# A change to a kernel

A Trainium2 kernel in Tile. Each change is traced through the code before it is run; then its result is given, and at the end why.

## The inputs

From the reference program:

~~~python
D_MODEL = 1024
BATCH = 1
SEQ = 1024
DEPTH = 1
DEC_BATCH = 1
DEC_SEQ = 1024
PAST_LEN = 128
HEAD_DIM = 64
N_HEADS_A = D_MODEL // (2 * HEAD_DIM)
N_HEADS_B = D_MODEL // (2 * HEAD_DIM)
N_KV_B = N_HEADS_B // 4
WIDTH_A = N_HEADS_A * HEAD_DIM
WIDTH_B = N_HEADS_B * HEAD_DIM
MIX_WIDTH = WIDTH_A + WIDTH_B
KV_WIDTH_B = N_KV_B * HEAD_DIM
IN_COLS = 3 * WIDTH_A + WIDTH_B + 2 * KV_WIDTH_B
IN_SPLITS = (WIDTH_A, 2 * WIDTH_A, 3 * WIDTH_A, 3 * WIDTH_A + WIDTH_B, 3 * WIDTH_A + WIDTH_B + KV_WIDTH_B)
DILATED_PATTERNS = ((128, 1), (512, 4), (2048, 16))
N_MEM = 256
N_HEADS_MEM = 4
HEAD_DIM_MEM = D_MODEL // N_HEADS_MEM
D_FF = 2816
CONV_W = 3
GRID_W = 64
ROPE_THETA = 10000.0
Q_BLOCK = 128
LN_EPS = 1e-5
RMS_EPS = 1e-6
kernel_name = 'hybrid_dilated_axial_gqa_encoder'
_first_inputs = setup_inputs
_narrow_inputs = setup_inputs
~~~

The reference program's inputs, by name, type and shape:

~~~text
x_prompt: float32 [1, 1024, 1024]
x_sample: float32 [1, 1024, 1024]
mem_prompt: float32 [1, 256, 1024]
mem_sample: float32 [1, 256, 1024]
w_in: float32 [1, 1024, 2304]
q_norm_g: float32 [1, 64]
k_norm_g: float32 [1, 64]
out_norm_a: float32 [1, 512]
out_norm_b: float32 [1, 512]
w_o: float32 [1, 1024, 1024]
ln1_g: float32 [1, 1024]
ln1_b: float32 [1, 1024]
wc_q: float32 [1, 1024, 1024]
wc_k: float32 [1, 1024, 1024]
wc_v: float32 [1, 1024, 1024]
wc_o: float32 [1, 1024, 1024]
ln2_g: float32 [1, 1024]
ln2_b: float32 [1, 1024]
w_up: float32 [1, 1024, 5632]
conv_w: float32 [1, 3, 2816]
conv_b: float32 [1, 2816]
w_down: float32 [1, 2816, 1024]
ln3_g: float32 [1, 1024]
ln3_b: float32 [1, 1024]
~~~

## The kernel

This version passes the check below. Parts that the changes do not touch are left out, as marked.

~~~python
import itertools
import math
from contextlib import ExitStack
import numpy as np
import concourse.bass as bass
import concourse.tile as tile
from concourse import mybir
F32 = mybir.dt.float32
F32R = mybir.dt.float32r
AF = mybir.ActivationFunctionType
ALU = mybir.AluOpType
X = mybir.AxisListType.X
D = 1024
T = 1024
NT = 8
NMEM = 256
DFF = 2816
NFF = DFF // 128
ALPHA = 2.0 ** 0.25
# ... lines 20 to 26 left out
def shape_constants():
    f = np.float32
    pos = np.arange(T)
# ... lines 30 to 38 left out
    ident = np.eye(128, dtype=f)
# ... lines 40 to 42 left out
    phase = np.where(cnt == 0, f(BIG), np.where(cnt == 1, f(0), -ln2)).astype(f)
    phase = phase.reshape(2, 128, 256).transpose(1, 0, 2)
    band = np.zeros((128, 3, 256), f)
    for j, (i, t0) in enumerate(((0, 0), (1, 64), (7, 768))):
        tq = 128 * i + np.arange(128)[:, None]
        m, rl = np.divmod(np.arange(256)[None, :], 64)
        r, l = np.divmod(rl, 16)
        tk = t0 + 64 * m + 4 * l + r
        band[:, j] = np.where(np.abs(tq - tk) <= 64, f(0), f(BIG))
    return {
        "tabs": np.ascontiguousarray(tabs.reshape(NT, 128, 8, 64).transpose(1, 0, 2, 3)),
        "ident": ident,
        "phase": np.ascontiguousarray(phase),
        "band": np.ascontiguousarray(band),
    }
def bcast_rows(ap, n):
    return bass.AP(tensor=ap.tensor, offset=ap.offset, ap=[[0, 128], [1, n]])
class Trunk:
    def __init__(self, ctx, tc, a, taps=None):
        self.ctx, self.tc, self.nc, self.a = ctx, tc, tc.nc, a
        self.taps = taps or {}
        nc = self.nc
        P = lambda name, bufs=1, **k: ctx.enter_context(tc.tile_pool(name=name, bufs=bufs, **k))
        self.dram = P("dram", 1, space=bass.MemoryType.DRAM)
        self.const = P("const")
        self.resid = P("resid", 2, side="right")
        self.raw = P("raw", 3, side="right")
        self.small = P("small", 4, side="right")
        self.psum = P("psum", 2, space=bass.MemoryType.PSUM)
        self.flip = 0
    def pA(self):
        return self.psum.tile([128, 1024], F32, name="pS")
    def pT(self):
        return self.psum.tile([128, 512], F32, name="pT")
    def pO(self):
        return self.psum.tile([128, 512], F32, name="pO")
    def pB(self):
        self.flip ^= 1
        return self.pT() if self.flip else self.pO()
    def copy(self, out, in_, scale=None):
        if scale is None:
            self.nc.scalar.activation(out, in_, AF.Copy)
        else:
            self.nc.scalar.activation(out, in_, AF.Copy, scale=scale)
    def split(self, hi, lo, src):
        self.copy(hi, src)
        self.dve_mark = self.nc.vector.tensor_sub(lo, src, hi.bitcast(F32))
    def wsplit(self, hi, lo, raw, act=False, dve=False):
        nc = self.nc
        if act:
            self.copy(hi, raw)
        else:
            nc.gpsimd.tensor_scalar(hi, raw, 1.0, 0.0, op0=ALU.mult, op1=ALU.add)
        return (nc.vector if dve else nc.gpsimd).tensor_sub(lo, raw, hi.bitcast(F32))
    def mm3(self, out, sh, sl, mh, ml, start, stop):
        mm = self.nc.tensor.matmul
        mm(out, sh, mh, start=start, stop=False)
        mm(out, sh, ml, start=False, stop=False)
        mm(out, sl, mh, start=False, stop=stop)
    def dma(self, out, in_, more=False):
        with ExitStack() as es:
            for i in ([self.sp_last] if self.sp_last else []) + ([self.hold.pop(0)] if self.hold and not more else []):
                es.enter_context(self.tc.issue_after(i.ins))
            self.sp_last = self.nc.sync.dma_start(out, in_)
    def rpow(self, out, ms, _=None):
        self.nc.gpsimd.tensor_tensor(out, ms, self.neghalf[:, :1].to_broadcast(list(ms.shape)), op=ALU.pow)
    def constants(self):
        nc, a, const = self.nc, self.a, self.const
        self.ident = const.tile([128, 128], F32, name="ident")
        nc.scalar.dma_start(self.ident, a["ident"])
        self.neghalf = const.tile([128, 1], F32, name="neghalf")
        nc.vector.memset(self.neghalf, -0.5)
    def conv_constants(self):
        nc, a, const = self.nc, self.a, self.const
        cw = const.tile([128, 128], F32, name="cw")
        nc.vector.memset(cw, 0.0)
        for j in range(3):
            nc.sync.dma_start(cw[j * NFF:(j + 1) * NFF], a["conv_w"][0, j].rearrange("(f c) -> f c", c=128))
        nc.sync.dma_start(cw[3 * NFF:4 * NFF], a["conv_b"][0].rearrange("(f c) -> f c", c=128))
        p = self.pB()
        nc.tensor.transpose(p[:, :128], cw, self.ident)
        self.cwt = const.tile([128, 4, NFF], F32, name="cwt")
        nc.vector.tensor_copy(self.cwt.rearrange("p j f -> p (j f)"), p[:, :4 * NFF])
    def mem_in(self, xl):
        nc, a = self.nc, self.a
        mm = [self.resid.tile([128, 2, 2, 2, 512], F32R, name="mT", tag="res") for _ in range(2)]
        self.mT = mT = [mm[i // 2][:, i % 2] for i in range(4)]
        for i in range(4):
            m = xl.tile([128, 2, 512], F32, name="xt")
            nc.sync.dma_start(m, a["memT"][:, 2 * i:2 * i + 2])
            self.split(mT[i][:, :, 0], mT[i][:, :, 1], m)
    def cross_prep(self, G, U):
        nc, a, tc = self.nc, self.a, self.tc
        with ExitStack() as es:
            P = lambda name, bufs, side="left": es.enter_context(
                tc.tile_pool(name=name, bufs=bufs, side=side, reuse_waits="tile"))
            ev = P("cev", 8)
            wp = [P(f"cwp{i}", 1) for i in range(4)]
            kp = P("ckt", 6)
# ... lines 142 to 144 left out
            def colblock(w, dt):
                r = self.raw.tile([128, 8, 128], F32, name="raw")
                nc.sync.dma_start(r, a[w][0].rearrange("(k p) c -> p k c", p=128)[:, :, dt * 128:(dt + 1) * 128])
                return r
            def proj(w, dt, scale):
                r = colblock(w, dt)
                t = next(wp).tile([128, 2, 8, 128], F32R, name="wcs")
                self.wsplit(t[:, 0], t[:, 1], r)
                p = self.pB()
                for k in range(8):
                    mk = mT[k // 2]
                    self.mm3(p, t[:, 0, k], t[:, 1, k], mk[:, k % 2, 0], mk[:, k % 2, 1], k == 0, k == 7)
                o = kp.tile([128, 2, 512], F32R, name="kvT")
                self.copy(o[:, 0], p, scale)
                nc.vector.scalar_tensor_tensor(o[:, 1], p, scale, o[:, 0].bitcast(F32),
                                               op0=ALU.mult, op1=ALU.subtract)
                return o
            for h in range(4):
                kt, wq = [], []
                for d in range(2):
                    dt = 2 * h + d
                    kt.append(proj("wc_k", dt, -0.0625))
                    r = self.raw.tile([128, D], F32, name="raw")
                    self.marks.append(nc.sync.dma_start(r, a["wc_qT"][dt * 128:(dt + 1) * 128]))
                    t = next(wp).tile([128, 2, 1024], F32R, name="wcs")
                    self.split(t[:, 0], t[:, 1], r)
                    wq.append(t)
                for k in range(8):
                    p = self.pB()
                    c = slice(k * 128, k * 128 + 128)
                    for d in range(2):
                        self.mm3(p, wq[d][:, 0, c], wq[d][:, 1, c], kt[d][:, 0], kt[d][:, 1], d == 0, d == 1)
                    o = ev.tile([128, 512], F32, name="gev", tag="cev")
                    if k % 2:
                        self.copy(o, p)
                    else:
                        nc.vector.tensor_copy(o, p)
                    cs = slice((h % 2) * 256, (h % 2) * 256 + 256)
                    for g in range(2):
                        nc.sync.dma_start(G[g][h // 2, k, :, cs], o[:, g * 256:(g + 1) * 256])
            for h in range(4):
                vt, wo = [], []
                for d in range(2):
                    dt = 2 * h + d
                    vt.append(proj("wc_v", dt, 1.0))
                    r = self.raw.tile([128, D], F32, name="raw")
                    self.marks.append(nc.sync.dma_start(r, a["wc_o"][0, dt * 128:(dt + 1) * 128]))
                    t = next(wp).tile([128, 2, 1024], F32R, name="wcs")
                    self.wsplit(t[:, 0], t[:, 1], r)
                    wo.append(t)
                for g in range(2):
                    for mt in range(2):
                        c = slice(g * 256 + mt * 128, g * 256 + mt * 128 + 128)
                        for n in range(2):
                            ns = slice(n * 512, n * 512 + 512)
                            p = self.pB()
                            for d in range(2):
                                self.mm3(p, vt[d][:, 0, c], vt[d][:, 1, c],
                                         wo[d][:, 0, ns], wo[d][:, 1, ns], d == 0, d == 1)
                            o = ev.tile([128, 512], F32, name="uev", tag="cev")
                            if n:
                                self.copy(o, p)
                            else:
                                nc.vector.tensor_copy(o, p)
                            self.last_out = nc.sync.dma_start(U[g][n, h * 2 + mt], o)
    def transpose_to(self, t8, k0, src, n):
        nc = self.nc
        p = self.pA()
        for k in range(n):
            nc.tensor.transpose(p[:, k * 128:(k + 1) * 128], src[:, k * 128:(k + 1) * 128], self.ident)
        v = p[:, :n * 128].rearrange("p (k c) -> p k c", k=n)
        self.split(t8[:, 0, k0:k0 + n], t8[:, 1, k0:k0 + n], v)
    def wload(self, src, n=512, fast=0, kps=range(4), after=None, tiles=None):
        out = []
        for kp in kps:
            r = self.raw.tile([128, 2, n], F32, name="raw")
            with self.tc.issue_after(after.ins) if after else ExitStack():
                self.w_dma = self.nc.sync.dma_start(r, src(kp))
            t = tiles[kp] if tiles else self.wts.tile([128, 2, 2, n], F32R, name="wts")
            self.wsplit(t[:, :, 0], t[:, :, 1], r, fast > 0, fast > 1 or (fast == 1 and kp % 2 == 0))
            out.append(t)
        return out
    def gemm(self, out, t8, w, ks=range(8)):
        for k in ks:
            wk = w[k // 2]
            self.mm3(out, t8[:, 0, k], t8[:, 1, k], wk[:, k % 2, 0], wk[:, k % 2, 1], k == 0, k == 7)
    def phase_in(self, g, S, tabd):
# ... lines 232 to 234 left out
        es = ExitStack()
        P = lambda name, bufs=1, side="right": es.enter_context(
            self.tc.tile_pool(name=name, bufs=bufs, side=side, reuse_waits="tile"))
        xl, tabp, wk, vs, t1p = P("xl", 2, "left"), P("tabs"), P("rope", 2), P("vs", 3), P("t1p", 4)
        xT = []
        def x_in(ct):
            xt = xl.tile([128, 8, 128], F32, name="xt")
            t8 = self.t8.tile([128, 2, 8, 128], F32R, name="t8")
            n = 2 if g == 0 and ct == 0 else 1
            for j in range(n):
                k = slice(j * 8 // n, (j + 1) * 8 // n)
                nc.sync.dma_start(xt[:, k], xd[ct, :, k])
                if g == 0 and ct in (1, 3):
                    self.wsplit(t8[:, 0, k], t8[:, 1, k], xt[:, k])
                else:
                    self.split(t8[:, 0, k], t8[:, 1, k], xt[:, k])
            xT.append(t8)
        tabs = tabp.tile([128, NT, 8, 64], F32, name="tabs")
        def load_tabs():
# ... lines 254 to 256 left out
            with self.tc.issue_after(self.w_dma.ins):
                for j in range(0, NT, 2):
                    nc.sync.dma_start(tabs[:, j:j + 2], a["tabs"][:, j:j + 2])
            for q, gn in ((0, "q_norm_g"), (1, "k_norm_g")):
# ... lines 261 to 263 left out
                nc.gpsimd.tensor_mul(c, c, gt[:, None, :].to_broadcast([128, NT, 64]))
# ... lines 265 to 271 left out
        def rope(p, nh, ct, tab, half):
            nb = 64 // (2 * half)
            pv = p.rearrange("p (h b s e) -> p h b s e", h=nh, b=nb, s=2)
            t1 = t1p.tile([128, 512], F32, name="t1")[:, :nh * 64]
            t2 = wk.tile([128, 512], F32, name="t2")[:, :nh * 64]
# ... lines 277 to 279 left out
            tv = t2.rearrange("p (h b s e) -> p h b s e", h=nh, b=nb, s=2)
# ... lines 281 to 287 left out
        def headnorm(p, t1, nh):
            sq = wk.tile([128, 512], F32, name="t2")[:, :nh * 64]
# ... lines 290 to 294 left out
            tv = t1.rearrange("p (h e) -> p h e", h=nh)
            nc.gpsimd.tensor_mul(tv, tv, ss[:, :, None].to_broadcast([128, nh, 64]))
        def va_out(p, ct):
            v = t1p.tile([128, 512], F32, name="t1")
# ... lines 299 to 306 left out
        def qk_out(t1, n, dst, ct, perm):
# ... lines 308 to 312 left out
            if perm:
                p = p.rearrange("p (k l r) -> p k l r", l=16, r=4)
                hi, lo = [v[:, l].rearrange("p k (m r l) -> p (k m) l r", m=2, r=4) for l in range(2)]
            else:
                p = p.rearrange("p (k c) -> p k c", k=n)
                hi, lo = v[:, 0], v[:, 1]
# ... lines 319 to 321 left out
        todo = []
        for ch in range(5):
# ... lines 324 to 329 left out
            first = []
            if ch == 0:
# ... lines 332 to 339 left out
                if g == 0:
                    first = [self.pB() for _ in range(4)]
# ... lines 342 to 345 left out
                w4 = self.resid.tile([128, 4, 2, 2, 256], F32R, name="res")
# ... lines 347 to 349 left out
            for ct in range(NT):
# ... lines 351 to 361 left out
                elif ch == 3:
                    t1 = rope(p, 8, ct, 4, 16)
                    headnorm(p, t1, 8)
                    todo.append((t1, 4, S["qb"], ct, False))
                else:
                    t1 = rope(p[:, :128], 2, ct, 6, 16)
# ... lines 368 to 380 left out
    def attention(self, g, S):
        nc, a = self.nc, self.a
        es = ExitStack()
        P = lambda name, bufs=1: es.enter_context(
            self.tc.tile_pool(name=name, bufs=bufs, reuse_waits="tile"))
# ... lines 386 to 406 left out
        gain = {}
        def gain_loads():
            for nme in ("out_norm_a", "out_norm_b"):
                gain[nme] = gn.tile([128, 512], F32, name=nme)
                self.dma(gain[nme], bcast_rows(a[nme], 512))
        o1s = self.resid.tile([128, 8, 512], F32, name="res")
        o2s = self.resid.tile([128, 8, 512], F32, name="res")
# ... lines 414 to 434 left out
        def a_loads(h):
# ... lines 436 to 444 left out
            hs = slice(h * 64, h * 64 + 128)
# ... lines 446 to 452 left out
        def a_unit(h, kind, u):
            e = {}
            def qk():
# ... lines 456 to 472 left out
                for n in range(4):
                    i = 4 * u + n
                    m = phase[:, i % 2] if kind == 0 else band[:, 0 if i == 0 else (2 if i == 7 else 1)]
                    nc.vector.tensor_tensor_reduce(out=s[:, n], in0=p[:, n * 256:(n + 1) * 256], in1=m,
                                                   scale=1.0, scalar=3.0e38, op0=ALU.add, op1=ALU.min,
# ... lines 478 to 482 left out
            def tp():
                s = e["s"]
                pt = e["pt"] = ptp.tile([128, 4, 2, 128], F32, name="pta", tag="pt")
                for half in range(2):
# ... lines 487 to 490 left out
                    o = pt[:, 2 * half:2 * half + 2].rearrange("p a b c -> p (a b c)")
                    if half:
                        nc.vector.tensor_copy(o, p)
                    else:
                        self.copy(o, p)
            def pv1():
                pt = e["pt"]
                po = self.pO()
                hs = slice((h % 2) * 64, (h % 2) * 64 + 64)
                for n in range(4):
                    i = 4 * u + n
                    for j in range(2):
                        if kind == 0:
                            v = hd[h]["v1"][:, 2 * (i // 2) + j, hs]
                        else:
                            v = hd[h]["v2"][:, 7 + j if i == 0 else (9 + j if i == 7 else i - 1 + j), hs]
                        nc.tensor.matmul(po[:, n * 64:(n + 1) * 64], pt[:, n, j], v, start=j == 0, stop=j == 1)
                dst = o1s if kind == 0 else o2s
                nc.vector.tensor_copy(dst[:, 4 * u:4 * u + 4, h * 64:(h + 1) * 64],
                                      po[:, :256].rearrange("p (t e) -> p t e", t=4))
            def pv2():
                pass
            return qk, tp, pv1, pv2
        cmb = {}
        def combine_head():
            o1v = S["o1"].rearrange("(l r) c -> l r c", r=4)
            s1v = S["s1"].rearrange("(l r) c -> l r c", r=4)
# ... lines 518 to 521 left out
            nc.sync.dma_start(st1n.rearrange("p t s h -> p t (s h)"), S["s1"].rearrange("(t p) c -> p t c", p=128))
# ... lines 523 to 534 left out
        def rmsnorm(o, gn):
            self.rmsnorm(o, gn, nm.tile([128, 512], F32, name="rsq"), sm.tile([128, 1], F32, name="rss"))
        def combine(ct):
            o1 = nm.tile([128, 512], F32, name="o1n")
            nc.sync.dma_start(o1, S["o1"][ct * 128:(ct + 1) * 128])
            v1_ = o1.rearrange("p (h e) -> p h e", h=8)
            v2_ = o2s[:, ct].rearrange("p (h e) -> p h e", h=8)
            with self.tc.issue_after(self.pool_mark.ins), self.tc.issue_after(self.dve_mark.ins):
                combine_rows(ct, o1, v1_, v2_)
        def combine_rows(ct, o1, v1_, v2_):
            nc.gpsimd.tensor_mul(v1_, v1_, cmb["w1"][:, ct, :, None].to_broadcast([128, 8, 64]))
            nc.vector.tensor_mul(v2_, v2_, cmb["w2"][:, ct, :, None].to_broadcast([128, 8, 64]))
            nc.gpsimd.tensor_add(o2s[:, ct], o2s[:, ct], o1)
            rmsnorm(o2s[:, ct], gain["out_norm_a"])
        bd = {}
        def b_loads(kv):
            if kv == 0:
                bd["v"] = slot(v2p).tile([128, 8, 2, 128], F32R, name="v2")
                self.dma(bd["v"].bitcast(F32), S["vb"].rearrange("(t p) h u e -> p t h (u e)", p=128))
                bd["ob"] = self.resid.tile([128, 8, 512], F32, name="res")
            bd["ks", kv] = k_load(S["kb"], kv)
        def b_q(h):
            bd["qs", h] = q_load(S["qb"], h)
        def b_unit(cp, h, cc):
            ct = 2 * cp + cc
            key = (cp, h)
            def qk():
# ... lines 562 to 564 left out
                p = self.pA()
                for n in range(2):
                    ns = slice(n * 512, n * 512 + 512)
                    for hl in range(2):
                        nc.tensor.matmul(p[:, ns], q[:, ct * 128:(ct + 1) * 128], ks[:, hl, ns],
# ... lines 570 to 573 left out
                nc.scalar.activation(s, p, AF.Exp, bias=mn, scale=-1.0, accum_out=bd["den", key][:, cc:cc + 1])
            def tp():
                s = bd.pop(("s", ct, h))
                if cc == 0:
                    bd["pt", key] = [ptp.tile([128, 8, 2, 128], F32R, name="ptb", tag="pt") for _ in range(2)]
                hi, lo = bd["pt", key]
                for half in range(2):
                    p = self.pT()
                    for c in range(4):
                        k = half * 4 + c
                        nc.tensor.transpose(p[:, c * 128:(c + 1) * 128], s[:, k * 128:(k + 1) * 128], self.ident)
                    kk = slice(half * 4, half * 4 + 4)
                    psplit(hi[:, kk, cc], lo[:, kk, cc], p, half == 1 and (cp, h) < (3, 5))
            def pv1():
                if cc == 0:
                    return
                hl = bd.pop(("pt", key))
                po = self.pO()
# ... lines 592 to 596 left out
                self.copy(ot[:64, 1], po[64:, :256])
                nc.vector.tensor_add(ot[:64, 0], po[:64, :256], ot[:64, 1])
            def pv2():
                if cc == 0:
                    return
                ot = bd.pop(("ot", key))
                rd = sm.tile([128, 2], F32, name="rd")
                nc.vector.reciprocal(rd, bd.pop(("den", key)))
                po = self.pO()
                for c in range(2):
                    nc.tensor.transpose(po[:, c * 64:(c + 1) * 64], ot[:64, 0, c * 128:(c + 1) * 128], self.ident[:64, :64])
                ob = bd["ob"]
                nc.vector.tensor_mul(ob[:, 2 * cp:2 * cp + 2, h * 64:(h + 1) * 64],
                                     po[:, :128].rearrange("p (t e) -> p t e", t=2),
                                     rd[:, :, None].to_broadcast([128, 2, 64]))
                if h == 7 and cp < 3:
                    for c in range(2):
                        rmsnorm(ob[:, 2 * cp + c], gain["out_norm_b"])
            return qk, tp, pv1, pv2
        units, hooks = [], {}
        def at(i, f, *args):
            hooks.setdefault(i, []).append((f, args))
# ... lines 619 to 628 left out
        for ct in range(NT):
# ... lines 630 to 634 left out
        for i in range(n + 4):
            for f, args in hooks.get(i, []):
                f(*args)
# ... lines 638 to 645 left out
        es.close()
        return o2s, bd["ob"]
    def rmsnorm(self, o, gn, sq, ss):
        nc = self.nc
        nc.scalar.activation(sq, o, AF.Square, accum_out=ss)
        nc.vector.tensor_scalar(ss, ss, 1.0 / 512, RMS_EPS, op0=ALU.mult, op1=ALU.add)
        self.rpow(ss, ss)
        nc.vector.scalar_tensor_tensor(o, o, ss, gn, op0=ALU.mult, op1=ALU.mult)
    def ln_load(self, i):
        nc, a = self.nc, self.a
        g = self.lnp.tile([128, D], F32, name="lng")
        b = self.lnp.tile([128, D], F32, name="lnb")
        nc.sync.dma_start(g, bcast_rows(a[f"ln{i}_g"], D))
        nc.sync.dma_start(b, bcast_rows(a[f"ln{i}_b"], D))
        return g, b
    def layernorm(self, y, gb, cut=0):
        nc = self.nc
        mv = self.small.tile([128, 2], F32, name="bmv")
        rs = self.small.tile([128, 2], F32, name="brs")
        st = self.small.tile([128, 2, 6], F32, name="bst")
        for j in range(2):
            nc.vector.bn_stats(st[:, j], y[:, j * 512:(j + 1) * 512])
        nc.vector.bn_aggr(mv, st)
        nc.vector.tensor_scalar_add(rs[:, 0:1], mv[:, 1:2], LN_EPS)
        self.rpow(rs[:, 0:1], rs[:, 0:1])
        l, r = slice(0, cut), slice(cut, D)
        if cut:
            nc.vector.scalar_tensor_tensor(y[:, l], y[:, l], mv[:, 0:1], gb[0][:, l],
                                           op0=ALU.subtract, op1=ALU.mult)
        nc.vector.tensor_scalar(rs[:, 1:2], mv[:, 0:1], rs[:, 0:1], -1.0, op0=ALU.mult, op1=ALU.mult)
        nc.scalar.activation(y[:, r], y[:, r], AF.Identity, bias=rs[:, 1:2], scale=rs[:, 0:1])
        last = nc.gpsimd.tensor_mul(y[:, r], y[:, r], gb[0][:, r])
        if cut:
            last = nc.gpsimd.tensor_add(y[:, r], y[:, r], gb[1][:, r])
            nc.vector.scalar_tensor_tensor(y[:, l], y[:, l], rs[:, 0:1], gb[1][:, l], op0=ALU.mult, op1=ALU.add)
# ... lines 681 to 692 stand in the diff
        self.dma(gain, bcast_rows(a["out_norm_b"], 512))
        gb = self.ln_load(1)
# ... lines 695 to 701 stand in the diff
            self.transpose_to(t8, 4, ob[:, ct], 4)
            mT.append(t8)
        for ct in range(2):
            m_t(ct)
        y = [self.resid.tile([128, 4, D], F32, name="res") for _ in range(2)]
        yt = lambda ct: y[ct // 4][:, ct % 4]
        x1T = []
        late = []
        for n in range(2):
# ... lines 711 to 717 stand in the diff
                p = self.pB()
                self.gemm(p, mT[ct], w)
                nc.vector.scalar_tensor_tensor(yt(ct)[:, ns], xr, ALPHA, p, op0=ALU.mult, op1=ALU.add)
                if n == 1:
                    self.layernorm(yt(ct), gb)
                    x1T.append(self.t8.tile([128, 2, 8, 128], F32R, name="t8"))
                    late.append(ct)
                    if len(late) > 2:
# ... lines 726 to 742 stand in the diff
                f, args = todo.pop(0)
                f(*args)
        pT = [[], []]
        for n in range(2):
            w = self.wload(lambda kp: G[g][n, 2 * kp:2 * kp + 2].rearrange("k p c -> p k c"), fast=1)
            for ct in range(NT):
                if ct % 2 == 0:
                    pp = self.t8.tile([128, 2, 2, 4, 128], F32R, name="t8")
                    pT[n] += [pp[:, 0], pp[:, 1]]
                p = self.pB()
# ... lines 753 to 759 stand in the diff
                    nc.scalar.activation(s[:, js], p[:, js], AF.Exp, bias=mn[:, j:j + 1], scale=-1.0,
                                         accum_out=den[:, j:j + 1])
                nc.vector.reciprocal(den, den)
                sv = s.rearrange("p (h k) -> p h k", h=2)
                nc.gpsimd.tensor_mul(sv, sv, den[:, :, None].to_broadcast([128, 2, 256]))
                drain(1)
                todo.append((self.transpose_to, (pT[n][ct], 0, s, 4)))
        for n in range(2):
            ns = slice(n * 512, n * 512 + 512)
            w = self.wload(lambda kp: U[g][n, 2 * kp:2 * kp + 2].rearrange("k p c -> p k c"), fast=1)
            for ct in range(NT):
                p = self.pB()
                for k in range(8):
                    t = pT[k // 4][ct]
                    self.mm3(p, t[:, 0, k % 4], t[:, 1, k % 4], w[k // 2][:, k % 2, 0], w[k // 2][:, k % 2, 1],
                             k == 0, k == 7)
                v = yt(ct)[:, ns]
                nc.vector.scalar_tensor_tensor(v, v, ALPHA, p, op0=ALU.mult, op1=ALU.add)
# ... lines 778 to 872 stand in the diff
        self.constants()
        dt = lambda name, shape: self.dram.tile(shape, F32, name=name)
        G = [dt(f"G{g}", [2, 8, 128, 512]) for g in range(2)]
        U = [dt(f"U{g}", [2, 8, 128, 512]) for g in range(2)]
        tabd = dt("tabd", [128, NT, 8, 64])
        stages = stages or ("in", "prep", "att", "mid", "ffn")
        dumps = {"G0": G[0], "U0": U[0]}
        for g in range(2):
            S = {"qa": dt(f"qa{g}", [128, 2, 4, T]), "ka": dt(f"ka{g}", [128, 2, 4, T]),
                 "va": dt(f"va{g}", [T, 512]), "vc": dt(f"vc{g}", [T, 512]), "vb": dt(f"vb{g}", [T, 2, 2, 64]),
                 "qb": dt(f"qb{g}", [128, 2, 4, T]), "kb": dt(f"kb{g}", [128, 2, 1, T]),
                 "o1": dt(f"o1{g}", [T, 512]), "s1": dt(f"s1{g}", [T, 16])}
            dumps.update({k + str(g): v for k, v in S.items()})
            def gemm_pools(es, n8):
                P = lambda name, bufs, side="left": es.enter_context(
# ... lines 888 to 895 stand in the diff
                    self.phase_in(g, S, tabd)
            if g == 0 and "prep" in stages:
                self.cross_prep(G, U)
            if "att" in stages:
                o2s, ob = self.attention(g, S)
                if "oa" in self.taps:
# ... lines 902 to 912 stand in the diff
            if k in dumps:
                nc.sync.dma_start(v, dumps[k])
def trunk(tc, aps, taps=None, stages=None):
    with ExitStack() as ctx:
        Trunk(ctx, tc, aps, taps).run(stages)
_INS = ["x_prompt", "x_sample", "mem_prompt", "mem_sample", "w_in", "q_norm_g", "k_norm_g", "out_norm_a", "out_norm_b",
        "w_o", "ln1_g", "ln1_b", "wc_q", "wc_k", "wc_v", "wc_o", "ln2_g", "ln2_b", "w_up", "conv_w", "conv_b",
        "w_down", "ln3_g", "ln3_b"]
# ... lines 921 to 927 stand in the diff
        arrays[f"xT{g}"] = np.ascontiguousarray(arrays[n].reshape(NT, 128, 8, 128).transpose(0, 3, 2, 1))
    mem = np.concatenate([arrays["mem_prompt"][0], arrays["mem_sample"][0]], 0)
    arrays["memT"] = np.ascontiguousarray(mem.reshape(512, 8, 128).transpose(2, 1, 0))
    arrays["wc_qT"] = np.ascontiguousarray(arrays["wc_q"][0].T)
    aps = {n: nc.dram_tensor(n, v.shape, mybir.dt.from_np(v.dtype), kind="ExternalInput").ap()
           for n, v in arrays.items()}
    for i in range(2):
        aps[f"out{i}"] = nc.dram_tensor(f"out{i}", (T, D), F32, kind="ExternalOutput").ap()
    with tile.TileContext(nc, schedule_with_timeline_sim=True) as tc:
        trunk(tc, aps)
    r = _run(nc, [arrays], core_ids=[0])
    return tuple(np.asarray(r.results[0][f"out{i}"]).reshape(1, T, D) for i in range(2))
~~~

## The check

Each version is built for the chip and then run in the instruction-level simulator with its race detector on. The run must end, and the outputs must be finite and agree with the reference within bounds. A version can fail by a data race, a semaphore race, a deadlock, NaN or inf, wrong values, a read of memory that it has not written, or a refusal by the build. The simulator fills memory that was never written with NaN and refuses most reads of bytes that still belong to an earlier tile. Tile gives a tile its slot at its first write; tiles of one tag take their slots in the order in which the code first writes them, while other ready work may be reordered; a deadlock over slots is found when the kernel is built.

## Change 1, to the kernel above

~~~diff
--- before.py
+++ after.py
@@ -681,12 +681,13 @@
         else:
             nc.vector.tensor_add(y, y, gb[1])
         return last
-    def phase_mid(self, g, S, o2s, ob, G, U):
+    def phase_mid(self, g, S, o2s, ob, G, U, yD):
         nc, a = self.nc, self.a
         es = ExitStack()
         P = lambda name, bufs=1: es.enter_context(
             self.tc.tile_pool(name=name, bufs=bufs, side="right", reuse_waits="tile"))
-        wk = P("mid", 2)
+        self.lnp = P("lnp")
+        wtile = lambda: self.wk.tile([128, 512], F32, name="wk")
         x = a["x_prompt" if g == 0 else "x_sample"][0]
         w_o = a["w_o"][0].rearrange("(k p) c -> p k c", p=128)
         gain = self.raw.tile([128, 512], F32, name="raw")
@@ -695,7 +696,7 @@
         mT = []
         def m_t(ct):
             if ct >= NT - 2:
-                self.rmsnorm(ob[:, ct], gain, wk.tile([128, 512], F32, name="cs"),
+                self.rmsnorm(ob[:, ct], gain, wtile(),
                              self.small.tile([128, 1], F32, name="rss"))
             t8 = self.t8.tile([128, 2, 8, 128], F32R, name="t8")
             self.transpose_to(t8, 0, o2s[:, ct], 4)
@@ -711,7 +712,7 @@
             ns = slice(n * 512, n * 512 + 512)
             w = self.wload(lambda kp: w_o[:, 2 * kp:2 * kp + 2, ns], fast=0, after=self.sp_last)
             for ct in range(NT):
-                xr = wk.tile([128, 512], F32, name="xr")
+                xr = wtile()
                 nc.sync.dma_start(xr, x[ct * 128:(ct + 1) * 128, ns])
                 if len(mT) < NT:
                     m_t(len(mT))
@@ -726,17 +727,45 @@
                         c = late.pop(0)
                         self.transpose_to(x1T[c], 0, yt(c), 8)
         gb = self.ln_load(2)
-        x2T = []
-        def x2t(x2, ct):
-            c = slice((ct % 4) * 128, (ct % 4) * 128 + 128)
-            for j in range(2):
-                p = self.pB()
-                for k in range(4):
-                    nc.tensor.transpose(p[:, k * 128:(k + 1) * 128],
-                                        yt(ct)[:, (4 * j + k) * 128:(4 * j + k + 1) * 128], self.ident)
-                for i in range(2):
-                    self.split(x2[2 * j + i][:, :, 0, c], x2[2 * j + i][:, :, 1, c],
-                               p[:, i * 256:(i + 1) * 256].rearrange("p (k c) -> p k c", k=2))
+        bt = {}
+        def btile(i):
+            bt[i] = [self.t8.tile([128, 4, 512], F32R, name="t8") for _ in range(2)]
+        def block(i, j, src):
+            c = slice(j * 128, j * 128 + 128)
+            self.split(bt[i][0][:, :, c], bt[i][1][:, :, c], src.rearrange("p (k t) -> p k t", k=4))
+        quarter = {1: (0, 0), 2: (1, 0), 3: (1, 1)}
+        rawq = lambda r, o, j: yt(2 * j + o)[:, r * 512:(r + 1) * 512]
+        def sums(j):
+            add, sub = [(nc.vector if j == 3 else nc.gpsimd).__getattribute__(o) for o in ("tensor_add", "tensor_sub")]
+            b11, b21, b12, b22 = rawq(0, 0, j), rawq(1, 0, j), rawq(0, 1, j), rawq(1, 1, j)
+            t3, t2, t1, t4 = [wtile() for _ in range(4)]
+            sub(t3, b22, b12)
+            add(t2, t3, b11)
+            sub(t1, b12, b11)
+            sub(t4, b21, t2)
+            for i, t in ((6, t2), (7, t3), (5, t1), (4, t4)):
+                block(i, j, t)
+        def x2t(ct):
+            p = self.pA()
+            for k in range(8):
+                nc.tensor.transpose(p[:, k * 128:(k + 1) * 128], yt(ct)[:, k * 128:(k + 1) * 128], self.ident)
+            self.copy(yt(ct)[:, :512], p[:, :512])
+            (nc.vector.tensor_copy if ct > 5 else self.copy)(yt(ct)[:, 512:], p[:, 512:])
+            j = ct // 2
+            if ct % 2 == 0:
+                if j:
+                    btile(j)
+                    for b in range(j):
+                        block(j, b, rawq(*quarter[j], b))
+                return
+            if j == 0:
+                for i in (6, 7, 5, 4):
+                    btile(i)
+            if j:
+                block(1, j, rawq(0, 0, j))
+            sums(j)
+            for i in range(2, j + 1):
+                block(i, j, rawq(*quarter[i], j))
         todo = [(self.transpose_to, (x1T[c], 0, yt(c), 8)) for c in late]
         def drain(keep):
             while len(todo) > keep:
@@ -753,7 +782,7 @@
                 self.gemm(p, x1T[ct], w)
                 mn = self.small.tile([128, 2], F32, name="cmn")
                 nc.vector.tensor_reduce(mn, p.rearrange("p (h k) -> p h k", h=2), axis=X, op=ALU.min)
-                s = wk.tile([128, 512], F32, name="cs")
+                s = wtile()
                 den = self.small.tile([128, 2], F32, name="cden")
                 for j in range(2):
                     js = slice(j * 256, j * 256 + 256)
@@ -778,95 +807,189 @@
                 if n == 0:
                     drain(0)
                 else:
-                    if ct % 4 == 0:
-                        x2T.append([self.t8.tile([128, 2, 2, 512], F32R, name="t8") for _ in range(4)])
-                    self.last_ln = self.layernorm(yt(ct), gb, 800 if ct == NT - 1 else 0)
+                    self.layernorm(yt(ct), gb, 800 if ct == NT - 1 else 0)
+                    nc.sync.dma_start(yD[ct], yt(ct))
                     drain(1)
-                    todo.append((x2t, (x2T[-1], ct)))
+                    todo.append((x2t, (ct,)))
         es.close()
-        return y, x2T, todo
-    def phase_ffn(self, g, y, x2T, todo, out):
+        return bt, todo
+    def ffn_up(self, B, todo, hD):
         nc, a = self.nc, self.a
         es = ExitStack()
         P = lambda name, bufs=1: es.enter_context(
             self.tc.tile_pool(name=name, bufs=bufs, side="right", reuse_waits="tile"))
-        wk = P("ffn", 2)
+        dp = P("ffd", 2)
         w_up = a["w_up"][0].rearrange("(k p) c -> p k c", p=128)
-        w_down = a["w_down"][0]
+        ORDER = (6, 1, 7, 5, 2, 4, 3)
+        spare = []
+        def granule():
+            if not spare:
+                t = self.wts.tile([128, 2, 2, 4, 128], F32R, name="wts")
+                spare.extend([t[:, 0], t[:, 1]])
+            return spare.pop(0)
+        def weights(f):
+            raw = []
+            for col in (f * 128, DFF + f * 128):
+                r = self.raw.tile([128, 8, 128], F32, name="raw")
+                nc.sync.dma_start(r, w_up[:, :, col:col + 128])
+                raw.append(r)
+            a11, a12, a21, a22 = raw[0][:, :4], raw[0][:, 4:], raw[1][:, :4], raw[1][:, 4:]
+            s1, s2, s3, s4 = [self.wk.tile([128, 4, 128], F32, name="wk") for _ in range(4)]
+            nc.gpsimd.tensor_add(s1, a21, a22)
+            nc.gpsimd.tensor_sub(s2, s1, a11)
+            nc.gpsimd.tensor_sub(s3, a11, a21)
+            nc.gpsimd.tensor_sub(s4, a12, s2)
+            w = {}
+            for i, src in zip(ORDER, (s2, a11, s3, s1, a12, a22, s4)):
+                w[i] = granule()
+                self.wsplit(w[i][:, 0], w[i][:, 1], src, True, i in (6, 7, 5, 3))
+            return w
+        class Tile_:
+            pass
+        def begin(f):
+            e = Tile_()
+            e.w = ready.pop(0)
+            u = self.resid.tile([128, 4096], F32, name="res") if f < 2 else sets[f % 2]
+            if f < 2:
+                sets.append(u)
+            e.c, e.v = u[:, :T], u[:, T:2 * T]
+            e.s1, e.u2, e.u3 = [u[:, 2 * T + 512 * i:2 * T + 512 * i + 512] for i in range(3)]
+            p = self.pA()
+            e.bank = {1: p[:, :512], 6: p[:, 512:], 7: self.pT(), 5: self.pO()}
+            for i, j in ((2, 1), (4, 7), (3, 5)):
+                e.bank[i] = e.bank[j]
+            return e
+        sets = []
+        def prod(e, i, hf=None):
+            cs = slice(0, 512) if hf is None else slice(256 * hf, 256 * hf + 256)
+            w, b, p = e.w[i], B[i], e.bank[i][:, cs]
+            for k in range(4):
+                for x, l in ((0, 0), (0, 1), (1, 0)):
+                    nc.tensor.matmul(p, w[:, x, k], b[l][:, k, cs], start=i in (1, 6, 7, 5) and k + x + l == 0,
+                                     stop=k == 3 and x == 1, skip_group_check=True)
+            q = lambda t: t[:, cs].rearrange("p (j t) -> p j t", t=128)
+            js = slice(0, 4) if hf is None else slice(2 * hf, 2 * hf + 2)
+            half = lambda t, o: t.rearrange("p (j o t) -> p j o t", j=4, o=2)[:, js, o]
+            add = nc.vector.tensor_add
+            if i == 1:
+                self.copy(e.s1[:, cs], p)
+                add(e.u2[:, cs], e.s1[:, cs], e.bank[6][:, cs])
+            elif i == 7:
+                add(e.u3[:, cs], e.u2[:, cs], p)
+            elif i == 5:
+                add(half(e.v, 1), q(e.u3), q(e.bank[5]))
+            elif i == 2:
+                self.copy(half(e.c, 0), q(e.bank[2]))
+            elif i == 4:
+                add(half(e.v, 0), q(e.u2), q(e.bank[4]))
+            elif i == 3:
+                add(half(e.c, 1), q(e.u2), q(e.bank[3]))
+        def end(e, f):
+            c, v = e.c, e.v
+            d = dp.tile([128, T], F32, name="d")
+            cw = lambda j: self.cwt[:, j, f:f + 1]
+            nc.scalar.activation(d, c, AF.Identity, bias=cw(3), scale=cw(1))
+            nc.vector.scalar_tensor_tensor(d[:, 1:], c[:, :T - 1], cw(0), d[:, 1:], op0=ALU.mult, op1=ALU.add)
+            nc.vector.scalar_tensor_tensor(d[:, :T - 1], c[:, 1:], cw(2), d[:, :T - 1], op0=ALU.mult, op1=ALU.add)
+            nc.scalar.activation(d, d, AF.Gelu)
+            nc.vector.tensor_mul(d, d, v)
+            nc.sync.dma_start(hD[f], d)
+        def x2t():
+            if todo:
+                fn, args = todo.pop(0)
+                fn(*args)
+        self.hs, self.wd = [], []
+        last = None
+        ready = [weights(0)]
+        for f in range(NFF):
+            e = begin(f)
+            if f == 0:
+                for i in ORDER:
+                    prod(e, i, 0)
+                    if i in (1, 4):
+                        x2t()
+                ready.append(weights(1))
+                for i in ORDER:
+                    prod(e, i, 1)
+            else:
+                for i in ORDER:
+                    prod(e, i)
+                    if last and i == 7:
+                        end(*last)
+                    if i == 5 and f < NFF - 1:
+                        ready.append(weights(f + 1))
+                    if f == NFF - 1 and i in (7, 5, 2):
+                        self.h_in(hD)
+                        if i != 2:
+                            self.wd_in(0)
+            last = (e, f)
+        end(*last)
+        es.close()
+    def h_in(self, hD):
+        f = len(self.hs)
+        r = self.raw.tile([128, T], F32, name="raw")
+        self.nc.sync.dma_start(r, hD[f])
+        h = self.t8.tile([128, 2, T], F32R, name="t8")
+        self.split(h[:, 0], h[:, 1], r)
+        self.hs.append(h)
+    def wd_in(self, n):
+        f = 2 * len(self.wd)
+        r = self.raw.tile([128, 2, 512], F32, name="raw")
+        self.nc.sync.dma_start(r, self.a["w_down"][0][f * 128:(f + 2) * 128, n * 512:(n + 1) * 512]
+                               .rearrange("(j p) c -> p j c", p=128))
+        t = self.wts.tile([128, 2, 2, 512], F32R, name="wts")
+        self.wsplit(t[:, :, 0], t[:, :, 1], r)
+        self.wd.append(t)
+    def ffn_down(self, B, yD, hD, out):
+        nc, a = self.nc, self.a
+        es = ExitStack()
+        self.lnp = es.enter_context(self.tc.tile_pool(name="lnp", bufs=1, side="right", reuse_waits="tile"))
         gb = self.ln_load(3)
+        y = [self.resid.tile([128, 4, D], F32, name="res") for _ in range(2)]
+        for i in range(2):
+            nc.sync.dma_start(y[i], yD[4 * i:4 * i + 4].rearrange("c p d -> p c d"))
         yt = lambda ct: y[ct // 4][:, ct % 4]
-        def up_w(f, col):
-            r = self.raw.tile([128, 8, 128], F32, name="raw")
-            nc.sync.dma_start(r, w_up[:, :, col:col + 128])
-            t = self.wts.tile([128, 2, 8, 128], F32R, name="wts")
-            if f == 0:
-                self.wsplit(t[:, 0], t[:, 1], r, True, True)
+        K0 = 12
+        hs = self.hs
+        def mm(p, f, ct, w, start, stop):
+            cs = slice(ct * 128, ct * 128 + 128)
+            h, t = hs[f], w[f // 2]
+            self.mm3(p, h[:, 0, cs], h[:, 1, cs], t[:, f % 2, 0], t[:, f % 2, 1], start, stop)
+        def evac(p, ct, n, first):
+            v = yt(ct)[:, n * 512:(n + 1) * 512]
+            if first:
+                nc.vector.scalar_tensor_tensor(v, v, ALPHA, p, op0=ALU.mult, op1=ALU.add)
             else:
-                with self.tc.issue_after(self.last_ln.ins) if f == 1 else ExitStack():
-                    self.wsplit(t[:, 0], t[:, 1], r)
-            return t
-        def up(p, t, hfs):
-            for k in range(8):
-                for w, l in ((0, 0), (0, 1), (1, 0)):
-                    for hf in hfs:
-                        nc.tensor.matmul(p[:, hf * 512:(hf + 1) * 512], t[:, w, k], x2T[hf][k // 2][:, k % 2, l],
-                                         start=k == 0 and w == 0 and l == 0, stop=k == 7 and w == 1)
-        def ff_tile(f):
-            tg, tv = up_w(f, f * 128), up_w(f, DFF + f * 128)
-            pg, pv = self.pA(), self.pA()
-            if f == 0:
-                up(pg, tg, (0,))
-                up(pv, tv, (0,))
-                for fn, args in todo:
-                    fn(*args)
-                up(pg, tg, (1,))
-                up(pv, tv, (1,))
-            else:
-                up(pg, tg, (0, 1))
-            c = wk.tile([128, T], F32, name="c")
-            cw = lambda j: self.cwt[:, j, f:f + 1]
-            nc.scalar.activation(c, pg, AF.Identity, bias=cw(3), scale=cw(1))
-            nc.vector.scalar_tensor_tensor(c[:, 1:], pg[:, :T - 1], cw(0), c[:, 1:], op0=ALU.mult, op1=ALU.add)
-            nc.vector.scalar_tensor_tensor(c[:, :T - 1], pg[:, 1:], cw(2), c[:, :T - 1], op0=ALU.mult, op1=ALU.add)
-            nc.scalar.activation(c, c, AF.Gelu)
-            if f:
-                up(pv, tv, (0, 1))
-            nc.vector.tensor_mul(c, c, pv)
-            h = self.t8.tile([128, 2, T], F32R, name="t8")
-            self.split(h[:, 0], h[:, 1], c)
-            return h
-        def down_w(f):
-            r = self.raw.tile([128, D], F32, name="raw")
-            nc.sync.dma_start(r, w_down[f * 128:(f + 1) * 128])
-            t = self.wts.tile([128, 2, D], F32R, name="wts")
-            self.wsplit(t[:, 0], t[:, 1], r)
-            return t
-        def down(f0, hs):
-            ws = [down_w(f0 + j) for j in range(len(hs))]
-            e = len(hs) - 1
+                nc.vector.tensor_add(v, v, p)
+        for lo, hi, n in ((0, K0, 0), (0, K0, 1), (K0, NFF, 0)):
+            bank = []
+            for _ in range(2):
+                p = self.pA()
+                bank += [p[:, :512], p[:, 512:], self.pT(), self.pO()]
+            if (lo, n) != (0, 0):
+                self.wd = [None] * (lo // 2)
+            for f in range(lo, hi):
+                if f % 2 == 0 and f // 2 >= len(self.wd):
+                    self.wd_in(n)
+                if n == 0:
+                    while len(hs) <= f:
+                        self.h_in(hD)
+                elif len(hs) < NFF:
+                    self.h_in(hD)
+                for ct in range(NT):
+                    mm(bank[ct], f, ct, self.wd, f == lo, f == hi - 1)
             for ct in range(NT):
-                cs = slice(ct * 128, ct * 128 + 128)
-                for n in range(2):
-                    ns = slice(n * 512, n * 512 + 512)
-                    p = self.pB()
-                    for j, h in enumerate(hs):
-                        self.mm3(p, h[:, 0, cs], h[:, 1, cs], ws[j][:, 0, ns], ws[j][:, 1, ns], j == 0, j == e)
-                    v = yt(ct)[:, ns]
-                    if f0 == 0:
-                        nc.vector.scalar_tensor_tensor(v, v, ALPHA, p, op0=ALU.mult, op1=ALU.add)
-                    else:
-                        nc.vector.tensor_add(v, v, p)
-                if f0 + e == NFF - 1:
-                    self.layernorm(yt(ct), gb, 896 if ct >= NT - 2 else 0)
-                    nc.sync.dma_start(out[ct * 128:(ct + 1) * 128], yt(ct))
-        hs = []
-        for f in range(0, NFF, 2):
-            new = [ff_tile(f), ff_tile(f + 1)]
-            if f and f < NFF - 2:
-                down(f - 2, hs)
-                hs = []
-            hs += new
-        down(NFF - 4, hs)
+                evac(bank[ct], ct, n, lo == 0)
+        self.wd = [None] * (K0 // 2)
+        for f in range(K0, NFF, 2):
+            self.wd_in(1)
+        for ct in range(NT):
+            p = self.pB()
+            for f in range(K0, NFF):
+                mm(p, f, ct, self.wd, f == K0, f == NFF - 1)
+            evac(p, ct, 1, False)
+            self.layernorm(yt(ct), gb, 896 if ct >= NT - 2 else 0)
+            nc.sync.dma_start(out[ct * 128:(ct + 1) * 128], yt(ct))
         es.close()
     def run(self, stages=None):
         nc, tc, a = self.nc, self.tc, self.a
@@ -888,8 +1011,8 @@
                     tc.tile_pool(name=name, bufs=bufs, side=side, reuse_waits="tile"))
                 self.wts = P("wts", 6)
                 self.t8 = P("t8", n8)
-                if n8 == 12:
-                    self.lnp = P("lnp", 1, "right")
+                if n8 == 14:
+                    self.wk = P("wk", 4, "right")
             with ExitStack() as es:
                 gemm_pools(es, 8)
                 if "in" in stages:
@@ -902,11 +1025,13 @@
                     nc.sync.dma_start(self.taps["oa"].rearrange("(t p) c -> p t c", p=128), o2s)
                     nc.sync.dma_start(self.taps["ob"].rearrange("(t p) c -> p t c", p=128), ob)
             with ExitStack() as es:
-                gemm_pools(es, 12)
+                gemm_pools(es, 14)
                 if "mid" in stages:
-                    y, x2T, todo = self.phase_mid(g, S, o2s, ob, G, U)
+                    yD, hD = dt(f"yD{g}", [NT, 128, D]), dt(f"hD{g}", [NFF, 128, T])
+                    B, todo = self.phase_mid(g, S, o2s, ob, G, U, yD)
                 if "ffn" in stages:
-                    self.phase_ffn(g, y, x2T, todo, a["out0" if g == 0 else "out1"])
+                    self.ffn_up(B, todo, hD)
+                    self.ffn_down(B, yD, hD, a["out0" if g == 0 else "out1"])
             if stages[-1] != "ffn":
                 break
         for k, v in self.taps.items():
@@ -921,7 +1046,7 @@
 def kernel(**inputs):
     import concourse.bacc as _bacc
     from concourse.bass_utils import run_bass_kernel_spmd as _run
-    nc = _bacc.Bacc("TRN2", target_bir_lowering=False, num_devices=1)
+    nc = _bacc.Bacc("TRN2", target_bir_lowering=False, num_devices=1, dynamic_dma_scratch_size=1024)
     arrays = {n: np.ascontiguousarray(inputs[n]) for n in _INS}
     arrays.update(shape_constants())
     for g, n in enumerate(("x_prompt", "x_sample")):
~~~

### Trace

1. Hunks in order.
 - `phase_mid` gains `yD`, makes `self.lnp` itself, and draws `xr`, `cs` and the norm scratch from `self.wk` (tag "wk", 4 slots of 2 KiB).
 - `x2T` becomes `bt`, seven hi/lo pairs in tag "t8". `x2t` transposes `yt(ct)` in place through `pA`; `sums` forms T-combinations.
 - Normed rows are stored to `yD[ct]`, and `todo` carries `(x2t, (ct,))`.
 - `ffn_up` does seven half-size products per feature tile in four banks (`pA` halves, `pT`, `pO`), uses "res" tiles as scratch and writes `hD[f]`.
 - `h_in`, `wd_in` and `ffn_down` reload h, weights and y, with eight banks accumulating over f.
 - `run`: t8 goes to 14 slots, pool "wk" is added, and there are DRAM tiles `yD`, `hD`.
 - `kernel`: `dynamic_dma_scratch_size=1024`.

2. Is the algebra right? With gate/value as rows and k halves as columns, s1=a21+a22, s2=s1-a11, s3=a11-a21, s4=a12-s2. For x: t3=b22-b12, t2=t3+b11, t1=b12-b11, t4=b21-t2. Winograd's fourth factor is t2-b21 and is subtracted; here its negative is added.
 `ORDER` (6,1,7,5,2,4,3) zips with (s2, a11, s3, s1, a12, a22, s4), which matches. `quarter` gives 1:b11, 2:b21, 3:b22. Signs agree.

3. Do the banks hold the right sums? `start=i in (1, 6, 7, 5) and k + x + l == 0` fires once each. Product 2 adds onto bank 1: P1+P2 = gate-even. `e.s1` saved P1 before that, and u2=P1+P6. Bank 7 gives u3=u2+P7, then product 4 adds: u2+P7+P4 = value-even. Bank 5 gives u3+P5 = value-odd, then product 3: u2+P5+P3 = gate-odd.
 `half` maps to token 256j+128o+t, which is ct*128+t, so the convolution sees natural order. Each vector add has one PSUM input, as the Trainium skill's PSUM page requires.

4. Does the f=0 split lose bits? The PSUM page says a first matmul clears the whole bank's bits. Product 1 with hf=1 clears bank 1, but columns 0:256 already received product 2 in the hf=0 loop, and only data is needed then. Could PE reorder product 1/hf=1 ahead of product 2/hf=0? Two TensorE accesses to one bank keep queue order, so no.

5. Are B blocks written before use? `x2t(c)` runs at ct=c+2 after that GEMM, since `drain(1)` precedes the append; todo leaves mid holding x2t(6), x2t(7). By then x2t(0..5) filled B6, B7, B5, B4, B1 and B2 for j=0..2. First half needs j=0,1. B3 arrives in x2t(6), called after product 1, and its `for b in range(j)` writes j=0,1,2; product 3 comes last. x2t(7) fills j=3 after product 4, before any hf=1. `bt` is the same dict, so `B[3]` exists by then.

6. t8 slots. During U, n=1, eight pp tiles are live. x2t(1) at ct=3 needs eight tiles; pairs (0,1),(2,3) are used up, leaving 4+8=12. x2t(2) at ct=4 brings 14. x2t(4) at ct=6 adds two after pair (4,5) is released: 14. x2t(6) adds the last two after the final pair. Peak 14 of 14.

7. Could "res" deadlock? Both slots belong to y when begin(0) makes u. Its first write, `self.copy(e.s1[:, cs], p)`, precedes x2t(6) in code, yet x2t(6) reads y[0] (yt(1), yt(3)). x2t(6) needs a second pS slot, two t8 slots and ACT/DVE time, none of them dependent on u. Other ready work may pass the blocked copy, so y[0] frees. PE has no trap: x2t(6)'s transposes come before product 2, the first one waiting on that copy. x2t(7) takes the pS slot freed by x2t(6). u1 gets y[1] after x2t(7). No cycle.

8. wts slots. weights(0) takes tiles 0..3 (second half of 3 spare); weights(1) takes that half and 4, 5, 6. Tile 6 is the seventh for six slots, and weights(1) is coded before hf=1. It waits for tile 0 (products 6 and 1, hf=1). Those need x2t(7) and the hf=0 evacuations, not weights(1). x2t(7)'s `wtile` set precedes weights(1)'s in tag order, and weights(0)'s four release before it. Middle trip: weights(f+1) follows product 5, with two tiles already done. Last: f=21 holds at most four tiles, and two wd tiles fit.

9. Scratch reuse: `sets[f % 2]` at f rewrites c at product 2; end(f-2) was issued in f-1 after product 7, so the dependency is tracked on one tile. Size: 2048+1536=3584 of 4096.

10. Down phase. At f=21 the h loads follow products 7, 5, 2, with B6, B1, B7 already finished, so slots exist. Round one uses h0..11. Round two loads h12 at f=0, h13 at f=1 into the two free slots; h14 at f=2 takes h0's, done at f=0; h21 at f=9. Round three and the tail use h12..21.
 `self.wd = [None] * (lo // 2)` gives index 6, so `wd_in` reads rows 12*128 onward. The tail holds five of six wts slots. Eight banks per round are separate, each starting at f==lo. ALPHA is applied once for each n; the later rounds add.

11. In-place y: the yD store reads `yt(ct)` before x2t overwrites it; Tile tracks that WAR, and the reload from `yD` in ffn_down is a tracked RAW. `hD` likewise: each `hD[f]` store precedes its `h_in`.

12. Space in the second pool block, per partition: t8 114688, wts 49152, res 32768, raw 12288, wk 8192, lnp or ffd 8192 = 225280. Printed const (ident 512, cw 512, cwt 352, neghalf padded 32) is 1408; six visible small tags about 896. Sum 227584. With a 1024-byte scratch about 228,200 can be used, leaving about 600. Small tags in left-out lines cannot be counted. The old block, about 204 KiB plus the same extras against 208, is consistent with this accounting. The smaller scratch concerns only SWDGE; every printed DMA is on sync or scalar.

13. Leftovers: `last_ln` has no printed reader now; `self.wk` exists whenever n8 is 14; lnp closes after all its readers are recorded, with tile-wise waits. GpSimd operands in `sums` and `weights` are SBUF.

14. No fault was found. The riskiest access is u's first write over y's slot, closed by x2t(6) depending on nothing in u. A thin margin is SBUF at about 600 bytes, with left-out tags unseen. The forecast is a pass, with a build refusal over space or slots as the main alternative.

Verdict before the run: it passes the check (chance of passing: 80 in 100).

### Result

The version deadlocked.

~~~text
DeadlockException: Deadlock detected!
Tile wk_7712 (needed by I-7713, InstDMACopy from kernel.py::716) is waiting for a slot of tag 'wk' (without tag= or offset=, a tile's tag is its name) of pool 'wk' (bufs=4); all of that tag's slots are held by wk_7540, wk_7583, wk_7626, wk_7669.
Tile lng_8280 (needed by I-8282, InstDMACopy from kernel.py::658) is waiting for a slot of tag 'lng' (without tag= or offset=, a tile's tag is its name) of pool 'lnp' (bufs=1); all of that tag's slots are held by lng_7484.
Tile lnb_8281 (needed by I-8283, InstDMACopy from kernel.py::659) is waiting for a slot of tag 'lnb' (without tag= or offset=, a tile's tag is its name) of pool 'lnp' (bufs=1); all of that tag's slots are held by lnb_7485.
Tile res_7518 (needed by I-7582, InstTensorScalarPtr from kernel.py::721) is waiting for a slot of tag 'res' (without tag= or offset=, a tile's tag is its name) of pool 'resid' (bufs=2); all of that tag's slots are held by res_3356, res_4449.
Tile wts_7878 (needed by I-7879, InstTensorScalarPtr from kernel.py::95) is waiting for a slot of tag 'wts' (without tag= or offset=, a tile's tag is its name) of pool 'wts' (bufs=6); all of that tag's slots are held by wts_7522, wts_7527, wts_7532, wts_7537, wts_7868, wts_7873.
Tile raw_8284 (needed by I-8285, InstDMACopy from kernel.py::222) is waiting for a slot of tag 'raw' (without tag= or offset=, a tile's tag is its name) of pool 'raw' (bufs=3); all of that tag's slots are held by raw_7482, raw_7876, raw_7881.
Tile pO_7735 (needed by I-7736, InstMatmult from kernel.py::99) is waiting for a slot of tag 'pO' (without tag= or offset=, a tile's tag is its name) of pool 'psum' (bufs=2); all of that tag's slots are held by pO_7557, pO_7643.
Tile pT_7784 (needed by I-7785, InstMatmult from kernel.py::99) is waiting for a slot of tag 'pT' (without tag= or offset=, a tile's tag is its name) of pool 'psum' (bufs=2); all of that tag's slots are held by pT_7600, pT_7686.
[cut]
~~~

## Trying a fix

The message is cut, but its first and fourth lines give the circle. `wk_7712` (line 716) is the fifth `xr`; `wk_7540`, `wk_7583`, `wk_7626` and `wk_7669` are the `xr` of ct 0 to 3. Each is freed by its evacuation into `yt(ct)`. I-7582 at line 721, the first, waits for "res", whose slots `res_3356` and `res_4449` are `o2s` and `ob`, read until `m_t(7)`. At ct=4 `m_t(6)` asks for norm scratch with `wtile()`, behind the fifth `xr` in tag "wk". The change merged "xr" and "cs" into that tag, so `m_t(6)` and `m_t(7)` can never finish. The scratch must precede the waiting `xr` tiles. Norming both rows before the loop does so without another slot; a separate pool would spend scarce SBUF. The later printed `wtile()` users show no such circle.

~~~diff
--- before.py
+++ after.py
@@ -696,7 +696,4 @@
         mT = []
         def m_t(ct):
-            if ct >= NT - 2:
-                self.rmsnorm(ob[:, ct], gain, wtile(),
-                             self.small.tile([128, 1], F32, name="rss"))
             t8 = self.t8.tile([128, 2, 8, 128], F32R, name="t8")
             self.transpose_to(t8, 0, o2s[:, ct], 4)
@@ -705,4 +702,6 @@
         for ct in range(2):
             m_t(ct)
+        for ct in range(NT - 2, NT):
+            self.rmsnorm(ob[:, ct], gain, wtile(), self.small.tile([128, 1], F32, name="rss"))
         y = [self.resid.tile([128, 4, D], F32, name="res") for _ in range(2)]
         yt = lambda ct: y[ct // 4][:, ct % 4]
~~~

The two scratches are written before any `xr`, and each is free after its Square. All of `m_t` then needs only "t8" and "pS", so `o2s` and `ob` are released, y gets its slots and the four `xr` drain. The patch adds no bytes and no tiles. The risk is what this early deadlock hid: 14 of 14 "t8" slots, y handed over to u in `ffn_up`, "wts" across `weights(1)`, and the bounds on the seven-product sums. Chance of passing: 73 in 100.

The patched version passed the check.

The pass confirms the circle and its cure: the norm scratches now come before every `xr`; the patched version was not run on a chip. The third and fourth `xr` loads now wait for the Squares of the two norms, whose scratches take two of the four slots first. The change stands whole. "The scratch must precede the waiting `xr` tiles" holds only while both share one tag: two tags of two slots each in "wk" could separate them within the same bytes, if `sums` and `weights` drew two tiles from each.

## Why change 1 failed

The rule stands under "The check": a tile takes its slot at its first write, and tiles of one tag do so in code order. A tile whose write feeds the release of the slots ahead of it must therefore not stand behind a tile that waits for them.

Before the change the pool "mid" kept `xr` and `cs` in two tags of two slots each, so the norm scratch never queued behind an `xr`.

On a chip. The build stops while the instructions are being ordered, so no program exists and nothing reaches a chip.

The trace in hindsight. Step 1 recorded that `xr`, `cs` and the norm scratch now share tag "wk" with 4 slots, but no later step ran the first GEMM loop of `phase_mid`. Step 7 asked "Could "res" deadlock?" only where y gives way to u. The earlier handover, `o2s` and `ob` giving way to `y = [self.resid.tile(...)`, was never visited. Step 14 therefore named the wrong handover as the riskiest.

It was assumed without a check that four shared slots serve as well as two tags of two. Counting would have shown otherwise: two `m_t` calls before the loop and one per trip, so `if ct >= NT - 2:` first asks for scratch at ct 4, after that trip's `xr`. The later handovers that steps 6, 7 and 8 counted built and ran in the patched version.

To carry over. When a change merges two tags into one, walk the first writes of the merged tag in code order and ask, wherever all its slots are held, whether their release needs a later tile of that same tag, including through slots of another pool such as "resid".
